# A change to a kernel

A Trainium2 kernel in raw Bass. Each change is traced through the code before it is run; then its result is given, and at the end why.

## The inputs

From the reference program:

~~~python
D_MODEL = 1024
BATCH = 1
SEQ = 1024
DEPTH = 2
N_MIXERS = 2
PLE_DIM = 256
EPS = 1e-6
NEG_BIG = -1e30
A_HEADS = 16
A_KV_HEADS = 4
A_GROUP = A_HEADS // A_KV_HEADS
A_HEAD_DIM = D_MODEL // A_HEADS
A_WIDTH = A_HEADS * A_HEAD_DIM
A_KV_WIDTH = A_KV_HEADS * A_HEAD_DIM
A_IN = A_WIDTH + 2 * A_KV_WIDTH + A_WIDTH
WINDOW = 128
BLOCK = 128
B_HEADS = 16
B_NOPE = 64
B_ROPE = 32
B_VDIM = 64
B_WIDTH = B_HEADS * B_VDIM
Q_LORA = 384
KV_LORA = 256
B_IN = Q_LORA + KV_LORA + B_ROPE + B_WIDTH
ROPE_THETA = 10000.0
Q_BLOCK = 128
N_A = (DEPTH + 1) // 2
N_B = DEPTH // 2
DEPTH_2 = 1
SSM_HEADDIM = 64
SSM_HEADS = 16
SSM_INNER = SSM_HEADS * SSM_HEADDIM
SSM_GROUPS = 2
SSM_HPG = SSM_HEADS // SSM_GROUPS
SSM_STATE = 64
CONV_K = 4
CHUNK = 128
CONV_DIM = SSM_INNER + 2 * SSM_GROUPS * SSM_STATE
ATT_HEADS = 8
ATT_HEADDIM = 128
ATT_INNER = ATT_HEADS * ATT_HEADDIM
N_BRANCHES = 2
IN_COLS = int(sum(IN_SPLITS))
_drawn_inputs = setup_inputs
def setup_inputs(seed=0):
    out = dict(first_inputs(seed))
    for name, value in second_inputs(seed + 1).items():
        if name != "x":
            out[name + "_2"] = value
    return out
def setup_inputs(seed=0):
    import zlib
    import numpy as np
    out = dict(_drawn_inputs(seed))
    spreads = {}
    factors = {'norm_g': 4.57,
     'a_sink': 45.376,
     'b_q_norm': 8.0,
     'b_kv_norm': 8.0,
     'ple_norm_g': 4.572,
     'b_ada_2': 7.773,
     'norm_w_2': 4.378,
     'conv_b_2': 25.476,
     'd_skip_2': 38.096,
     'ssm_norm_w_2': 6.324,
     'b_gate_2': 31.485}
    for name, (base, spread) in spreads.items():
        noise = np.random.default_rng([zlib.crc32(name.encode()), seed]).standard_normal(out[name].shape)
        drawn = base * np.exp(spread * noise) if base else spread * noise
        out[name] = __import__('jax').numpy.asarray(drawn.astype(out[name].dtype))
    for name, factor in factors.items():
        out[name] = (out[name] * factor).astype(out[name].dtype)
    return out
~~~

## The kernel

This version passes the check below. Parts that the changes do not touch are left out, as marked.

~~~python
from contextlib import ExitStack
import concourse.bass as bass
from concourse import mybir
F32 = mybir.dt.float32
F32R = mybir.dt.float32r
ALU = mybir.AluOpType
ACT = mybir.ActivationFunctionType
AX = mybir.AxisListType.X
P = 128
T = 1024
H = 512
EPS = 1e-6
# ... lines 13 to 103 left out
        self.at, self.sems, self.count, self.owner, self.last, self.seen = {}, {}, {}, {}, {}, {}
# ... lines 105 to 109 left out
    def up(self, e, name, *key, by=1):
        what = name[2:] if name[:2] in ("a ", "b ", "c ") else name.split("/")[0]
        s = self.sem(what)
        assert self.owner.setdefault(what, id(e)) == id(e), name
        self.count[what] += by
        assert (name, *key) not in self.at, (name, *key)
        self.at[(name, *key)] = (what, self.count[what])
        self.last[id(e)] = (what, self.count[what])
        return s, by
    def landed(self, e, name, *key):
        return self.up(e, name, *key, by=16)
    def wait_ge(self, e, *event):
        if self.table is None:
            return
        name, value = self.table[event]
        if self.seen.get((id(e), name), 0) < value:
            self.seen[id(e), name] = value
            e.wait_ge(self.sem(name), value)
# ... lines 128 to 134 left out
        self.at[key] = self.last[id(e)]
def program(nc, io, table):
    xT, pT, wflat, wada, vecs, rows, cst, abias, tabs, out = io
    stack = ExitStack()
    with stack:
        on = Flow(nc, stack, table)
        pe, dv, ac, po, sp = nc.tensor, nc.vector, nc.scalar, nc.gpsimd, nc.sync
# ... lines 142 to 144 left out
        for it in PLAN:
            WOFF.append(WOFF[-1] + P * block_width(it))
        BLK = {}
        for i, it in enumerate(PLAN):
# ... lines 149 to 152 left out
        def at(off, shape, dt=F32):
            names[0] += 1
            return nc.alloc_sbuf_tensor_at(f"t{names[0]}", shape, dt, offset=off)
# ... lines 156 to 163 left out
        def region(off):
            c = [off]
            def f(shape, dt=F32):
                c[0] += size(shape)
                assert c[0] <= 229344, c[0] - 229344
                return at(c[0] - size(shape), shape, dt)
            return f
        def half(hf):
            return slice(hf * H, hf * H + H)
        ps = stack.enter_context(nc.psum_tensor("ps", [P, 8, H], F32))
# ... lines 174 to 180 left out
        ident, tri = csb[:, 0, :], csb[:, 1, :]
        idr = sb([P, P], F32R)
        mnr = sb([P, P], F32R)
        ones = sb([P, P])
# ... lines 185 to 190 left out
        ada = sb([P, 24])
# ... lines 192 to 194 left out
        OO = UO + 65536
# ... lines 196 to 211 left out
        freed = [[] for _ in range(8)]
        turn = {}
        def next_bank(*bs):
            turn[bs] = turn.get(bs, -1) + 1
            return bs[turn[bs] % len(bs)]
        def wait_bank(b):
            for event in freed[b]:
                on.wait_ge(pe, *event)
        def low(i):
# ... lines 221 to 235 left out
        def w_lo(e, i):
            if i < NW and e is (dv if low(i) == "wlo_dv" else po):
                n = block_width(PLAN[i])
                on.wait_ge(e, "whi", i)
                e.tensor_tensor(wlo[i % 2][:, 0:n], raw[i % 2][:, 0:n], whi[i % 2][:, 0:n], ALU.subtract) \
                    .then_inc(*on.up(e, low(i), i))
# ... lines 242 to 245 left out
        def mm(o, l, r, start, stop):
            return pe.matmul(o, l, r, start=start, stop=stop)
# ... lines 248 to 251 left out
        def lin(i, hf, b, hi, lo, need, frees, mid=None):
            nk, m, wh, wl = block(i)
            on.wait_ge(pe, "whi", i)
            on.wait_ge(pe, low(i), i)
# ... lines 256 to 265 left out
        def total(st, hf, b, acc, *need):
# ... lines 267 to 269 left out
            mm(ps[:, b, :], ones[:, :], acc[:, half(hf)], True, True).then_inc(*on.up(pe, "sums/tot", st, hf))
            freed[b] = [("ln", st, hf)]
        def rstd(st, hf, b, acc, n):
            on.wait_ge(ac, "sums/tot", st, hf)
            ac.activation(acc[:, half(hf)], ps[:, b, :], ACT.Ln, bias=eps[:, 0:1], scale=1.0 / n).then_inc(*on.up(ac, "ln", st, hf))
            on.wait_ge(ac, "ln", st, hf)
            ac.activation(acc[:, half(hf)], acc[:, half(hf)], ACT.Exp, scale=-0.5).then_inc(*on.up(ac, "rstd", st, hf))
# ... lines 277 to 283 left out
        bank = {}
        mneg = tmp[0][:, 0:P]
        def setup():
# ... lines 287 to 289 left out
            sp.dma_start(row[:, :], rows[:, 576:592]).then_inc(*on.landed(sp, "cst", 3))
# ... lines 291 to 318 left out
        def stage_a():
            V, Z = BLK["av"], BLK["az"]
# ... lines 321 to 325 left out
            def tensor():
                for k in range(8):
                    for j in range(2):
                        nk, m, wh, wl = block(V[j])
                        on.wait_ge(pe, "whi", V[j])
                        on.wait_ge(pe, low(V[j]), V[j])
# ... lines 332 to 356 left out
            def scalar():
# ... lines 358 to 372 left out
                for n in range(8):
                    for hf in range(2):
                        if hf:
                            w_hi(Z[n] + 2)
                        for q in turns[2 * hf:2 * hf + 2] if n == 0 else ():
# ... lines 378 to 380 left out
                            ac.activation(to, src, ACT.Copy).then_inc(*on.up(ac, "vh", *q))
# ... lines 382 to 386 left out
            def vector():
# ... lines 388 to 407 left out
                for n in range(8):
                    for hf in range(2):
                        for q in turns[2 * hf:2 * hf + 2] if n == 0 else ():
                            on.wait_ge(dv, "vh", *q)
                            hi, to, src = turned(q)
                            dv.tensor_tensor(to, src, hi, ALU.subtract).then_inc(*on.up(dv, "vl", *q))
                        on.wait_ge(dv, "mm", Z[n], hf)
                        to, before = T_z[n, hf]
                        on.wait_ge(dv, *before)
                        dv.tensor_tensor(to, ps[:, bank[Z[n], hf], :], RA[:, half(hf)], ALU.mult).then_inc(*on.up(dv, "zs", "A", n, hf))
                    for c in range(6):
                        to = adacc[:, c * H:(c + 1) * H]
                        on.wait_ge(dv, f"ada{c}", n)
# ... lines 421 to 429 left out
            def sync():
                for i in V:
                    w_load(i + 4)
                for n in range(8):
                    w_load(Z[n] + 4)
                    for k in (0, 1) if n == 0 else (n + 1,):
                        for c in range(6) if k < 8 else ():
# ... lines 437 to 440 left out
                            sp.dma_start(adr[c][:, :], wada[k * P:(k + 1) * P, c * H:(c + 1) * H]).then_inc(*on.landed(sp, f"ada{c}", k))
# ... lines 442 to 452 left out
        def stage_attn_a():
# ... lines 454 to 485 left out
            def ada_sums():
# ... lines 487 to 492 left out
                t.then_inc(*on.up(pe, "sums/ada"))
# ... lines 494 to 538 left out
            def scalar():
                def exps(i):
# ... lines 541 to 546 left out
                    ac.activation(M[:, 12:16], M[:, 12:16], ACT.Exp).then_inc(*on.up(ac, "a exp sink", i))
                def pt_hi(i):
                    for j in range(around(i)[1]):
# ... lines 550 to 553 left out
                        ac.activation(PTh[:, j, :, :], src, ACT.Copy).then_inc(*on.up(ac, "a pT_hi", i, j))
                def project(g):
                    for hf, src, ready in k_pieces(g):
                        if g % 2 == 0:
# ... lines 558 to 562 left out
                            ac.activation(kq2[64 * hf:64 * hf + 64, :], kq[64:128, :], ACT.Copy).then_inc(*on.up(ac, "k2", g, hf))
                        for x in range(2):
# ... lines 565 to 567 left out
                            ac.activation(Kh[64 * x:64 * x + 64, half(hf)], src, ACT.Copy).then_inc(*on.up(ac, "kqh", "k", g, hf, x))
                    for n in range(2):
                        for hf in range(2):
# ... lines 571 to 575 left out
                            for w in range(2):
                                ac.activation(QQ[0:64, 2 * n + w, half(hf)], kq[64 * w:64 * w + 64, :], ACT.Copy).then_inc(*on.up(ac, "kqh", "q", g, n, hf, w))
                for i in range(NA + 3):
                    if i % 8 == 0 and i < NA:
                        project(i // 8)
                        if i == 0:
                            on.wait_ge(ac, "ada", 2)
# ... lines 583 to 593 left out
            def vector():
# ... lines 595 to 629 left out
                def ada_out():
                    on.wait_ge(dv, "sums/ada")
                    dv.tensor_tensor(ada[:, :], ps[:, bank["ada"], 0:24], vec[:, VOFF["bada"]:VOFF["bada"] + 24], ALU.add).then_inc(*on.up(dv, "ada"))
                    on.wait_ge(dv, "ada")
                    dv.scalar_tensor_tensor(gsc[:, :], ada[:, 8:16], 1.0, vec[:, VOFF["nw2"]:VOFF["nw2"] + 8], ALU.add, ALU.mult) \
                        .then_inc(*on.up(dv, "ada", 1))
                    on.wait_ge(dv, "ada", 1)
                    dv.tensor_tensor(gsc[:, :], gsc[:, :], vec[:, VOFF["fng"]:VOFF["fng"] + 8], ALU.mult).then_inc(*on.up(dv, "ada", 2))
# ... lines 638 to 670 left out
                def pt_lo(i):
                    for j in range(around(i)[1]):
                        on.wait_ge(dv, "a pT_hi", i, j)
                        src = ps[:, (6, 0, 1)[j], :].rearrange("p (r q) -> p r q", r=4)
                        dv.tensor_tensor(PTl[:, j, :, :], src, PTh[:, j, :, :], ALU.subtract).then_inc(*on.up(dv, "a pT_lo", i, j))
                for i in range(NA + 3):
                    if i % 8 == 0 and i < NA:
                        project(i // 8)
                        if i == 0:
                            ada_out()
                            on.wait_ge(dv, "ada", 2)
# ... lines 682 to 698 left out
            def gpsimd():
# ... lines 700 to 705 left out
                for i in range(NA + 3):
                    if i % 8 == 0 and i < NA:
# ... lines 708 to 710 left out
                        if i == 0:
                            on.wait_ge(po, "ada", 2)
# ... lines 713 to 731 left out
            def og_hi(k, hf):
                on.wait_ge(ac, "U free", "pe")
                on.wait_ge(ac, "a og", 8 * (k // 2) + 4 * hf + 3, 1)
                ac.activation(Uh[:, k, half(hf)], OG[:, k, half(hf)], ACT.Copy).then_inc(*on.up(ac, "uh", "O", k, hf))
            def og_lo(e, k, hf):
                name = low_of(og_order, k, hf)
                if e is (dv if name == "ul" else po):
                    on.wait_ge(e, "uh", "O", k, hf)
                    e.tensor_tensor(Ul[:, k, half(hf)], OG[:, k, half(hf)], Uh[:, k, half(hf)], ALU.subtract).then_inc(*on.up(e, name, "O", k, hf))
# ... lines 741 to 809 left out
        def stage_ple(j, st, nxt):
# ... lines 811 to 814 left out
            steps, rows_done, had = [], [], set()
# ... lines 816 to 844 left out
            def vector():
                on.wait_ge(dv, "p_hi", j, 0)
                dv.tensor_tensor(Pl[:, 0, :], praw[0][:, :], Ph[:, 0, :], ALU.subtract).then_inc(*on.up(dv, "p_lo", j, 0))
# ... lines 848 to 897 left out
            def scalar():
                for k in range(2):
                    on.wait_ge(ac, f"p{k}", j)
                    ac.activation(Ph[:, k, :], praw[k][:, :], ACT.Copy).then_inc(*on.up(ac, "p_hi", j, k))
# ... lines 902 to 914 left out
            def gpsimd():
                on.wait_ge(po, "p_hi", j, 1)
                po.tensor_tensor(Pl[:, 1, :], praw[1][:, :], Ph[:, 1, :], ALU.subtract).then_inc(*on.up(po, "p_lo_po", j, 1))
# ... lines 918 to 970 left out
        def rope_gpsimd(ta, tb, hi, lo, key):
# ... lines 972 to 977 left out
            po.tensor_tensor(lo, ta[64:96], hi, ALU.subtract).then_inc(*on.up(po, "roped", *key, 2))
            on.settled(po)
        def stage_b():
            LQ, LK, LR, Z = BLK["bq"], BLK["bkv"], BLK["brope"][0], BLK["bz"]
# ... lines 982 to 990 left out
            every = tuple(range(8))
# ... lines 992 to 1041 left out
            def normed(w, C, T_, gain):
                name = "c" + w
                for hf in range(2):
                    for k in range(last[w] + 1):
# ... lines 1046 to 1050 left out
                        if k < 2:
                            on.wait_ge(dv, name + "_hi", k, hf)
                            dv.tensor_tensor(C[1][:, k, half(hf)], to, C[0][:, k, half(hf)], ALU.subtract).then_inc(*on.up(dv, name + "_lo", k, hf))
            def normed_hi(w, C, T_):
                name = "c" + w
                for hf in range(2):
                    rstd(w, hf, bank[w, hf], acc_of[w], dim[w])
                    for k in range(last[w] + 1):
                        on.wait_ge(ac, name, k, hf)
                        ac.activation(C[0][:, k, half(hf)], T_[k, hf][0], ACT.Copy).then_inc(*on.up(ac, name + "_hi", k, hf))
# ... lines 1061 to 1090 left out
            def gpsimd():
# ... lines 1092 to 1095 left out
                for hf in range(2):
                    on.wait_ge(po, "cq_hi", 2, hf)
                    po.tensor_tensor(CQ[1][:, 2, half(hf)], T_q[2, hf][0], CQ[0][:, 2, half(hf)], ALU.subtract).then_inc(*on.up(po, "cq_lo_po", 2, hf))
# ... lines 1099 to 1123 left out
        def stage_attn_b():
# ... lines 1125 to 1214 left out
            def scalar():
# ... lines 1216 to 1219 left out
                for i in range(NI + 4):
                    if 3 <= i < NI + 3:
                        for c in range(2):
# ... lines 1223 to 1226 left out
                            ac.activation(to, src, ACT.Copy).then_inc(*on.up(ac, "b pT_hi", i - 3, c))
                    if 1 <= i < NI + 1:
# ... lines 1229 to 1234 left out
                        ac.activation(Pm[u][:, :], o, ACT.Exp, bias=bm[:, c0:c0 + 1], accum_out=bm[:, c0 + 1:c0 + 2]).then_inc(*on.up(ac, "b exp", i - 1))
                    if i >= 5 and i % 2:
# ... lines 1237 to 1241 left out
                        ac.activation(t[vr, 0:256], ps[64:128, 6, 0:256], ACT.Copy).then_inc(*on.up(ac, "b out_lo", p))
# ... lines 1243 to 1250 left out
            def pair_ac(r, s):
                if s < 2:
# ... lines 1253 to 1257 left out
                    ac.activation(vb[s][:, :], ps[:, bank[HV[r], s], :], ACT.Copy).then_inc(*on.up(ac, "vb", r, s))
                else:
# ... lines 1260 to 1263 left out
                    ac.activation(to, src, ACT.Copy).then_inc(*on.up(ac, "b v_hi", r, s - 2))
# ... lines 1265 to 1271 left out
            def head_ac(h, s):
                hf = s % 2
                if s < 2:
# ... lines 1275 to 1279 left out
                    ac.activation(Qs[h % 2][0][0:64, half(hf)], ps[0:64, bank[HQ[h], hf], :], ACT.Copy, scale=B_SCALE).then_inc(*on.up(ac, "q_hi", h, hf))
                else:
# ... lines 1282 to 1287 left out
                    ac.activation(Ks[h % 2][0][0:64, half(hf)], src, ACT.Copy).then_inc(*on.up(ac, "k_hi", h, hf))
                    if h % 2 == 0:
                        if h:
                            on.wait_ge(ac, "k_lo", h - 1, hf)
                        ac.activation(RA[64 * hf:64 * hf + 64, 0:H], ps[64:128, bank[HK[h // 2], hf], :], ACT.Copy).then_inc(*on.up(ac, "b k2", h, hf))
            def vector():
# ... lines 1294 to 1298 left out
                for i in range(NI + 4):
                    if 3 <= i < NI + 3:
                        for c in range(2):
                            on.wait_ge(dv, "b pT_hi", i - 3, c)
                            to, src = turned(i - 3, c, 1)
                            dv.tensor_tensor(to, src, turned(i - 3, c, 0)[0], ALU.subtract).then_inc(*on.up(dv, "b pT_lo", i - 3, c))
# ... lines 1305 to 1331 left out
            def pair_dv(r, s):
                if s >= 2:
                    to, src = v_turned(r, s - 2, 1)
                    on.wait_ge(dv, "b v_hi", r, s - 2)
                    dv.tensor_tensor(to, src, v_turned(r, s - 2, 0)[0], ALU.subtract).then_inc(*on.up(dv, "b v_lo", r, s - 2))
            def head_dv(h, s):
# ... lines 1338 to 1344 left out
                else:
                    src, _ = k_source(h, hf)
                    on.wait_ge(dv, "k_hi", h, hf)
                    dv.tensor_tensor(Ks[h % 2][1][0:64, half(hf)], src, Ks[h % 2][0][0:64, half(hf)], ALU.subtract).then_inc(*on.up(dv, "k_lo", h, hf))
# ... lines 1349 to 1395 left out
        def stage_split_b():
# ... lines 1397 to 1400 left out
            for k, hf in order:
                ready(ac, k, hf)
                ac.activation(Uh[:, k, half(hf)], OG[:, k, half(hf)], ACT.Copy).then_inc(*on.up(ac, "uh", "P", k, hf))
            for e in (dv, po):
                after(e, "end attn B")
                for k, hf in order:
                    name = low_of(order, k, hf)
                    if e is (dv if name == "ul" else po):
                        on.wait_ge(e, "uh", "P", k, hf)
                        e.tensor_tensor(Ul[:, k, half(hf)], OG[:, k, half(hf)], Uh[:, k, half(hf)], ALU.subtract).then_inc(*on.up(e, name, "P", k, hf))
# ... lines 1411 to 1419 left out
        X = region(OO)
        XS = X([P, 8, T])
        BT, CT = X([P, T]), X([P, T])
        XDT = X([P, 8, H])
        BK = X([P, 8, P])
        CB = X([P, 8, P])
        PS = X([P, 8, H])
        MLO = OO + 32768 + 8192 + 16384 + 4096 + 4096 + 16384
        ML = [X([P, T]) for _ in range(2)]
        CP = [X([P, T]), at(YO + 61440, [P, T])]
# ... lines 1430 to 1439 stand in the diff
            rows_ = [(k, hf) for hf in range(2) for k in range(8)]
            T_ = tmps([((k, hf), ("ul", "C", k, hf)) for k, hf in rows_])
            for hf in range(2):
                for st, acc in (("D", RB), ("C", RC)):
                    b = bank[st, hf] = next_bank(*every)
                    total(st, hf, b, acc, ("acc", st, 7, hf))
                    freed[b] = [("norm/both", hf)]
            def vector():
                for hf in range(2):
                    rb, rc = RB[:, half(hf)], RC[:, half(hf)]
                    on.wait_ge(dv, "sums/tot", "C", hf)
# ... lines 1451 to 1462 left out
                for k in range(8):
                    for hf in range(2):
                        h = hT[:, k, half(hf)]
                        on.wait_ge(dv, "rstd", "D", hf)
                        dv.scalar_tensor_tensor(h, h, v("fng", k), RB[:, half(hf)], ALU.mult, ALU.mult).then_inc(*on.up(dv, "x2 out", k, hf))
            def low_part(k, hf):
                on.wait_ge(dv, "uh", "C", k, hf)
                dv.scalar_tensor_tensor(Ul[:, k, half(hf)], T_[k, hf][0], ada[:, k:k + 1], Uh[:, k, half(hf)], ALU.add, ALU.subtract) \
                    .then_inc(*on.up(dv, "ul", "C", k, hf))
            def scalar():
                for hf in range(2):
                    on.wait_ge(ac, "norm/both", hf)
                    ac.activation(RC[:, half(hf)], RC[:, half(hf)], ACT.Ln, bias=eps[:, 1:2], scale=1.0 / T).then_inc(*on.up(ac, "ln", "C", hf))
# ... lines 1476 to 1481 stand in the diff
                    ac.activation(Uh[:, k, half(hf)], T_[k, hf][0], ACT.Identity, bias=ada[:, k:k + 1]).then_inc(*on.up(ac, "uh", "C", k, hf))
                for hf in range(2):
                    ac.activation(RB[:, half(hf)], RB[:, half(hf)], ACT.Ln, bias=eps[:, 0:1], scale=1.0 / (T * EPS)).then_inc(*on.up(ac, "ln", "D", hf))
                for hf in range(2):
                    on.wait_ge(ac, "ln", "D", hf)
                    ac.activation(RB[:, half(hf)], RB[:, half(hf)], ACT.Exp, scale=-0.5).then_inc(*on.up(ac, "rstd", "D", hf))
            def sync():
                for k in range(8):
                    on.wait_ge(sp, "x2 out", k, 1)
                    sp.dma_start(x2d[k], hT[:, k, :]).then_inc(*on.landed(sp, "x2d", k))
            vector()
            scalar()
# ... lines 1494 to 1500 stand in the diff
            XB, DTF = BLK["xbc"], BLK["dtf"][0]
            T_d = tmps([(hf, ("sums/dt T", 0)) for hf in range(2)])
            def dst(n):
                return XS[:, n, :] if n < 8 else (BT, CT)[n - 8][:, :]
            def tensor():
                for q, n in enumerate(X_ORDER):
# ... lines 1507 to 1510 left out
                    for hf in range(2):
                        bank[XB[q], hf] = lin(XB[q], hf, next_bank(*every), Uh, Ul, need_c, [("conv in", q, hf)])
            def step_sizes():
                for hf in range(2):
                    bank[DTF, hf] = lin(DTF, hf, next_bank(*every), Uh, Ul, need_c, [("dt", hf)])
                b = bank["dt"] = next_bank(*every)
                wait_bank(b)
                for hf in range(2):
                    on.wait_ge(pe, "dt", hf)
                    for c in range(4):
                        t = pe.transpose(ps[:, b, (4 * hf + c) * 24:(4 * hf + c + 1) * 24], T_d[hf][0][0:24, c * P:(c + 1) * P], ident[0:24, 0:24])
                t.then_inc(*on.up(pe, "sums/dt T", 0))
                freed[b] = [("steps/soft", 0)]
            def cumsums():
# ... lines 1525 to 1536 stand in the diff
                        softplus()
                    if n == 4:
                        sums()
                    w = VOFF["cw"] + 4 * n
                    for hf in range(2):
                        to, x = dst(n)[:, half(hf)], xin[n % 2]
# ... lines 1543 to 1546 left out
                        on.wait_ge(dv, "steps/xin zero")
# ... lines 1548 to 1552 left out
            def softplus():
                n = [0]
                def done(ins):
                    ins.then_inc(*on.up(dv, "steps/soft", n[0]))
                    on.wait_ge(dv, "steps/soft", n[0])
                    n[0] += 1
                S, E, D, Q = s_[:, :], e_[:, :], d_[:, :], q_[:, :]
                on.wait_ge(dv, "sums/dt T", 0)
                on.wait_ge(dv, "rw")
                done(dv.tensor_tensor(S, ps[:, bank["dt"], 0:192], rw[:, 0:192], ALU.add))
                done(dv.tensor_tensor(S, S, rw[:, 192:384], ALU.mult))
                done(dv.tensor_scalar(E, S, -1.0, None, ALU.mult))
                done(dv.tensor_tensor(E, E, S, ALU.min))
                on.wait_ge(dv, "steps_exp/soft", 0)
                done(dv.tensor_scalar(D, E, 2.0, None, ALU.add))
                done(dv.reciprocal(D, D))
                done(dv.tensor_tensor(E, E, D, ALU.mult))
                done(dv.tensor_tensor(D, E, E, ALU.mult))
                done(dv.tensor_scalar(Q, D, 1.0 / 17, None, ALU.mult))
                for m in (15, 13, 11, 9, 7, 5, 3):
                    done(dv.scalar_tensor_tensor(Q, Q, 1.0 / m, D, ALU.add, ALU.mult))
                done(dv.scalar_tensor_tensor(Q, Q, 1.0, E, ALU.add, ALU.mult))
# ... lines 1575 to 1581 stand in the diff
                dv.tensor_copy(tot[:, :], ps[:, bank["cum"], 192:384]).then_inc(*on.up(dv, "steps/cum out", 1))
                on.wait_ge(dv, "steps/cum out", 1)
                dv.tensor_tensor(dec[:, :, :], tv[:, :, 0:16], nv[:, :, 0:16], ALU.add).then_inc(*on.up(dv, "steps/cum dec"))
                dv.memset(noff[:, 0, :], 0.0).then_inc(*on.up(dv, "steps/noff", 0))
# ... lines 1586 to 1591 stand in the diff
                        for hf in range(2):
                            if hf:
                                w_hi(DTF + 2)
                            to, before = T_d[hf]
                            on.wait_ge(ac, "mm", DTF, hf)
                            on.wait_ge(ac, *before)
                            ac.activation(to[0:24], ps[0:24, bank[DTF, hf], :], ACT.Copy).then_inc(*on.up(ac, "dt", hf))
# ... lines 1599 to 1606 stand in the diff
                        ac.activation(dec[:, :, :], dec[:, :, :], ACT.Exp).then_inc(*on.up(ac, "steps_exp/cum", 1))
                    for hf in range(2):
                        if hf:
                            w_hi(XB[q] + 2)
                        on.wait_ge(ac, "mm", XB[q], hf)
                        earlier = [p for p in range(q) if X_ORDER[p] % 2 == n % 2]
                        if earlier:
                            on.wait_ge(ac, "conv", earlier[-1], 1, 3)
                        ac.activation(xin[n % 2][:, 3 + hf * H:3 + hf * H + H], ps[:, bank[XB[q], hf], :], ACT.Copy).then_inc(*on.up(ac, "conv in", q, hf))
# ... lines 1616 to 1623 left out
            def sync():
                for q, n in enumerate(X_ORDER):
                    if n == 2:
                        on.wait_ge(sp, "ul", "C", 7, 1)
                        on.wait_ge(sp, "x2 out", 7, 1)
                        sp.dma_start(rw[:, :], rows[:, 0:576]).then_inc(*on.landed(sp, "rw"))
# ... lines 1630 to 1637 left out
        def stage_ssd():
# ... lines 1639 to 1654 left out
            T_ = tmps(users)
            sbank = {}
            def everything_in(e):
                on.wait_ge(e, "xb", X_ORDER[-1], 1)
                on.wait_ge(e, "steps_exp/cum", 1)
# ... lines 1660 to 1666 stand in the diff
                    on.wait_ge(pe, "xb", 8, 1)
                    transpose4(ps[:, b, :], BT[:, half(c2)]).then_inc(*on.up(pe, "ssd_T/b", c2))
                    freed[b] = [("bk", c2)]
                for g in range(2):
                    rg = slice(64 * g, 64 * g + 64)
                    for c2 in range(2):
                        b = sbank["cb", g, c2] = next_bank(2, 3)
                        wait_bank(b)
                        on.wait_ge(pe, "xb", 9, 1)
                        for c in range(4):
                            cc = slice((4 * c2 + c) * P, (4 * c2 + c + 1) * P)
                            t = mm(ps[:, b, c * P:(c + 1) * P], BT[rg, cc], CT[rg, cc], True, True)
                        t.then_inc(*on.up(pe, "cb", g, c2))
                        freed[b] = [("cb out", g, c2)]
                    segments(8 * g)
                    for c in range(8):
                        b = sbank["xdt", g, c] = next_bank(0, 1, 2, 3, 6, 7)
# ... lines 1684 to 1686 left out
                        for j in range(4):
                            t = pe.transpose(ps[:, b, j * P:(j + 1) * P], XS[:, 4 * g + j, c * P:(c + 1) * P], ident)
                        t.then_inc(*on.up(pe, "ssd_T/x", g, c))
                        freed[b] = [("xdt", g, c)]
                    gate_pe(4 * g, 0)
                    for c in range(7):
                        b = sbank["states", g, c] = next_bank(0, 1, 2, 3)
# ... lines 1694 to 1697 left out
                        freed[b] = [("state", g, c, 1)]
# ... lines 1699 to 1706 left out
                            gate_pe(t, hf)
                on.ends(pe, "end ssd", "pe")
            def gate_pe(t, hf):
                bank[ZS[t], hf] = lin(ZS[t], hf, next_bank(6, 7), Uh, Ul, need_c, [("zs_silu", "C", t, hf)])
            def segments(h):
# ... lines 1712 to 1721 stand in the diff
                rg = slice(64 * g, 64 * g + 64)
                cols = slice(P * (t % 4), P * (t % 4) + P)
                on.wait_ge(pe, "state", g, 6, 1)
                for hf in range(2):
                    wait_bank(hf)
                    for c in range(4):
                        cc = 4 * hf + c
                        x = mm(ps[:, hf, c * P:(c + 1) * P], PS[rg, cc, cols], CT[rg, cc * P:(cc + 1) * P], True, True)
                    x.then_inc(*on.up(pe, "y earlier", t, hf))
                    freed[hf] = [("y decayed", t, hf)]
            def own_chunk(h):
# ... lines 1733 to 1735 left out
                for hf in range(2):
                    b = 2 + hf
                    wait_bank(b)
                    for c in range(4):
                        cc = 4 * hf + c
                        x = mm(ps[vr, b, c * P:(c + 1) * P], XDT[:, cc, 64 * r:64 * r + 64], ML[h % 2][:, cc * P:(cc + 1) * P], True, True)
                    x.then_inc(*on.up(pe, "y", h, hf))
                    freed[b] = [("y own", h // 2, hf)] if h % 2 else []
            def vector():
                everything_in(dv)
                for g in range(2):
                    for c2 in range(2):
                        on.wait_ge(dv, "cb", g, c2)
                        src = ps[:, sbank["cb", g, c2], :].rearrange("p (c n) -> p c n", c=4)
                        dv.tensor_tensor(CB[:, 4 * c2:4 * c2 + 4, :], src, tri.unsqueeze(1).to_broadcast([P, 4, P]), ALU.mult) \
                            .then_inc(*on.up(dv, "cb out", g, c2))
                    weigh_dv(8 * g)
                    for c in range(8):
# ... lines 1754 to 1757 left out
                        dv.tensor_tensor(XDT[:, c, :].rearrange("p (h n) -> p h n", h=8), src, spv[:, c, 8 * g:8 * g + 8].unsqueeze(2).to_broadcast([P, 8, 64]), ALU.mult) \
# ... lines 1759 to 1761 left out
                    for c in range(7):
                        nx = PS[rg, c + 1, :]
                        on.wait_ge(dv, "state", g, c - 1, 1)
                        dv.tensor_tensor(nx.rearrange("p (h n) -> p h n", h=8), PS[rg, c, :].rearrange("p (h n) -> p h n", h=8),
                                         etot[rg, c, 8 * g:8 * g + 8].unsqueeze(2).to_broadcast([64, 8, 64]), ALU.mult).then_inc(*on.up(dv, "state", g, c, 0))
# ... lines 1767 to 1780 left out
            def pair_out(t):
                for hf in range(2):
                    y, E = XS[:, t, half(hf)], CP[t % 2][:, half(hf)]
                    on.wait_ge(dv, "y earlier", t, hf)
                    on.wait_ge(dv, "decay in", 2 * t + 1, hf)
# ... lines 1786 to 1804 left out
            def weigh_dv(h):
                g, M = h // 8, ML[h % 2]
                for hf in range(2):
                    on.wait_ge(dv, "seg", h, hf)
                    if h >= 2:
                        on.wait_ge(dv, "y", h - 2, 1)
                    for c in range(4):
                        cc = 4 * hf + c
# ... lines 1813 to 1817 left out
            def scalar():
                everything_in(ac)
                for c2 in range(2):
                    on.wait_ge(ac, "ssd_T/b", c2)
                    ac.activation(BK[:, 4 * c2:4 * c2 + 4, :].rearrange("p c n -> p (c n)"), ps[:, sbank["bk", c2], :], ACT.Copy).then_inc(*on.up(ac, "bk", c2))
# ... lines 1823 to 1850 left out
            def weigh_ac(h):
                M, E, vr = ML[h % 2], CP[h // 2 % 2], slice(64 * (h % 2), 64 * (h % 2) + 64)
                for hf in range(2):
                    on.wait_ge(ac, "segs", h, hf)
                    ac.activation(M[:, half(hf)], M[:, half(hf)], ACT.Exp).then_inc(*on.up(ac, "l exp", h, hf))
                    if h >= 4:
                        on.wait_ge(ac, "y out", h // 2 - 2, hf)
                    ac.activation(E[vr, half(hf)], ps[vr, 4 + hf, :], ACT.Exp).then_inc(*on.up(ac, "decay in", h, hf))
            def gpsimd():
                everything_in(po)
                for g in range(2):
                    for c in range(7):
# ... lines 1863 to 1865 left out
                        po.tensor_tensor(to.rearrange("p (h n) -> p h n", h=8), XDT[:, c, :].rearrange("p (h n) -> p h n", h=8),
                                         dec[:, c, 8 * g:8 * g + 8].unsqueeze(2).to_broadcast([P, 8, 64]), ALU.mult).then_inc(*on.up(po, "xd", g, c))
# ... lines 1868 to 1954 left out
        Y = region(YO)
# ... lines 1956 to 1959 left out
        Pf = [Y([P, T])] + [at(TMPO + 4096 * i, [P, T]) for i in range(2)]
# ... lines 1961 to 1963 left out
        def stage_attn_c():
# ... lines 1965 to 1976 left out
            def tensor():
                for n in range(8):
                    for hf in range(2):
                        bank[FZ[n], hf] = lin(FZ[n], hf, next_bank(0, 1, 2, 3), Uh, Ul, need_c, [("z", "C", n, hf)])
                for s in range(8):
                    head(0, s, next_bank(4, 5, 6, 7))
# ... lines 1983 to 2002 left out
            def head(h, s, b):
                if parts[s]:
                    W, hf = parts[s]
                    frees = {id(FQ): [("fq_lo", h, hf)], id(FK): [("fk_lo", h, hf)], id(FV): [("vf", h, hf)]}[id(W)]
                    bank[W[h], hf] = lin(W[h], hf, b, Uh, Ul, need_c, frees)
                else:
# ... lines 2009 to 2018 stand in the diff
                s, w = h % 2, i % 2
                nk, qs = width(i), slice(b * P, b * P + P)
                for x in [2 * w] if b < 4 else [2 * w, 2 * w + 1]:
                    wait_bank(x)
                    freed[x] = [("c max", i)]
# ... lines 2024 to 2029 left out
            def turn_p(i):
                b, w = i % 8, i % 3
                for x in [4] if b < 4 else [4, 5]:
                    wait_bank(x)
                    freed[x] = [("c pT_hi", i), ("c pT_lo", i)]
                on.wait_ge(pe, "c probs_dv", i)
                for j in range(b + 1):
                    t = pe.transpose(ps[:, 4 + j // 4, (j % 4) * P:(j % 4 + 1) * P], Pf[w][:, j * P:(j + 1) * P], ident)
                t.then_inc(*on.up(pe, "c pT", i))
            def turn_v(h, c):
# ... lines 2040 to 2042 left out
                freed[5] = [("c v_hi", h, c), ("c v_lo", h, c)]
            def values(p):
# ... lines 2045 to 2054 left out
                freed[6] = [("c og", p)]
            def scalar():
# ... lines 2057 to 2064 left out
                for i in range(NF + 4):
                    if 3 <= i < NF + 3:
# ... lines 2067 to 2070 left out
                        ac.activation(to, src, ACT.Copy).then_inc(*on.up(ac, "c pT_hi", i - 3))
                    if 1 <= i < NF + 1:
                        nk, S, c0 = width(i - 1), Pf[(i - 1) % 3], 4 * ((i - 1) % 4)
                        on.wait_ge(ac, "c shift", i - 1)
                        ac.activation(S[:, 0:nk], S[:, 0:nk], ACT.Exp, bias=fm[:, c0 + 1:c0 + 2], accum_out=fm[:, c0 + 2:c0 + 3]) \
                            .then_inc(*on.up(ac, "c exp", i - 1))
                    if i < NF and i % 8 in (3, 4):
# ... lines 2078 to 2081 left out
                        ac.activation(Vfh[:, 4 * c:4 * c + 4, :], ps[:, 5, :].rearrange("p (a m) -> p a m", a=4), ACT.Copy).then_inc(*on.up(ac, "c v_hi", h, c))
# ... lines 2083 to 2093 left out
            def head_ac(h, s):
                if parts[s]:
# ... lines 2096 to 2100 left out
                    if W is FV:
                        if h:
                            on.wait_ge(ac, "c vT", h - 1, 1)
                        ac.activation(Vf[:, half(hf)], src, ACT.Copy).then_inc(*on.up(ac, "vf", h, hf))
# ... lines 2105 to 2107 left out
                    if W is FQ:
                        ac.activation(Qf[h % 2][0][:, half(hf)], src, ACT.Copy, scale=C_SCALE).then_inc(*on.up(ac, "fq_hi", h, hf))
                    else:
                        ac.activation(Kf[h % 2][0][:, half(hf)], src, ACT.Copy).then_inc(*on.up(ac, "fk_hi", h, hf))
                else:
                    hf = s - 6
                    on.wait_ge(ac, "sums/f", h, hf)
                    if h >= 2:
                        on.wait_ge(ac, "c max", 8 * (h - 2) + 7)
                    for c in range(4):
                        cc = 4 * hf + c
# ... lines 2119 to 2121 left out
            def vector():
# ... lines 2123 to 2126 left out
                for i in range(NF + 4):
# ... lines 2128 to 2134 left out
                    if 3 <= i < NF + 3:
                        on.wait_ge(dv, "c pT_hi", i - 3)
                        to, src = turned(i - 3, PFl)
                        dv.tensor_tensor(to, src, turned(i - 3, PFh)[0], ALU.subtract).then_inc(*on.up(dv, "c pT_lo", i - 3))
# ... lines 2139 to 2195 left out
        def stage_merge():
# ... lines 2197 to 2224 left out
            def scalar():
                for k, hf in order:
                    on.wait_ge(ac, "c og", 4 * k + 2 * hf + 1)
                    ac.activation(OS[0][:, k, half(hf)], OG[:, k, half(hf)], ACT.Copy).then_inc(*on.up(ac, "uh", "A2", k, hf))
# ... lines 2229 to 2244 left out
            def merged_hi(k, hf):
                on.wait_ge(ac, "U free C", "pe")
                on.wait_ge(ac, "merged", k, hf)
                ac.activation(Uh[:, k, half(hf)], OG[:, k, half(hf)], ACT.Copy).then_inc(*on.up(ac, "uh", "M", k, hf))
            def merged_lo(e, k, hf):
                name = low_of(order_m, k, hf)
                if e is (dv if name == "ul" else po):
                    on.wait_ge(e, "uh", "M", k, hf)
                    e.tensor_tensor(Ul[:, k, half(hf)], OG[:, k, half(hf)], Uh[:, k, half(hf)], ALU.subtract).then_inc(*on.up(e, name, "M", k, hf))
            def split_lo(e):
                for k, hf in order:
                    name = low_of(order, k, hf)
                    if e is (dv if name == "ul" else po):
                        on.wait_ge(e, "uh", "A2", k, hf)
                        e.tensor_tensor(OS[1][:, k, half(hf)], OG[:, k, half(hf)], OS[0][:, k, half(hf)], ALU.subtract).then_inc(*on.up(e, name, "A2", k, hf))
# ... lines 2260 to 2309 left out
        def stage_end():
# ... lines 2311 to 2321 left out
            def vector():
                after(dv, "end merge", of=("pe", "ac", "po"))
                for n in range(8):
                    for hf in range(2):
# ... lines 2326 to 2328 left out
                        dv.scalar_tensor_tensor(y, ps[:, bank[CO[n], hf], :], ada[:, 16 + n:17 + n], y, ALU.mult, ALU.add).then_inc(*on.up(dv, "res", n, hf))
# ... lines 2330 to 2377 left out
def build(nc, xT, pT, wflat, wada, vecs, rows, cst, abias, tabs, out):
    aps = (xT, pT, wflat, wada, vecs, rows, cst, abias, tabs)
    draft = type(nc)("TRN2", target_bir_lowering=False, num_devices=1)
    io = [draft.dram_tensor(f"in_{n}", a.shape, F32, kind="ExternalInput").ap() for n, a in enumerate(aps)]
    io.append(draft.dram_tensor("out0", out.shape, F32, kind="ExternalOutput").ap())
    program(nc, (*aps, out), program(draft, io, None))
def kernel(**inputs):
# ... lines 2385 to 2411 left out
    rows = np.ascontiguousarray(np.broadcast_to(r, (P, r.size)))
# ... lines 2413 to 2432 left out
~~~

## The check

Each version is built for the chip and then run in the instruction-level simulator with its race detector on. The run must end, and the outputs must be finite and agree with the reference within bounds. A version can fail by a data race, a semaphore race, a deadlock, NaN or inf, wrong values, a read of memory that it has not written, or a refusal by the build. The simulator fills memory that was never written with NaN and refuses most reads of bytes that still belong to an earlier tile.

## Change 1, to the kernel above

~~~diff
--- before.py
+++ after.py
@@ -1430,10 +1430,11 @@
         xin = [at(MLO, [P, 3 + T]), at(MLO + 4128, [P, 3 + T])]
         rw = X([P, 576])
         s_, e_, d_, q_, sp_ = (X([P, 192]) for _ in range(5))
-        nacs, tot = X([P, 192]), X([P, 192])
+        AF, tot = rw[:, 384:576], d_
+        nacs = X([P, 192])
         dec, etot = X([P, 8, 16]), X([P, 8, 16])
-        Z = region(229344 - 1024)
-        AF, noff = Z([P, 192]), Z([P, 8, 8])
+        Z = region(229344 - 4096 - 384)
+        noff, pick, SG = Z([P, 8, 8]), Z([64, 24], F32R), at(229344 - 4096, [64, T], F32R)
         every = tuple(range(8))
         need_c = lambda k, hf: [("uh", "C", k, hf), ("ul", "C", k, hf)]
         def stage_norm():
@@ -1476,6 +1477,7 @@
                 for hf in range(2):
                     on.wait_ge(ac, "ln", "C", hf)
                     ac.activation(RC[:, half(hf)], RC[:, half(hf)], ACT.Exp, scale=-0.5).then_inc(*on.up(ac, "rstd", "C", hf))
+                on.wait_ge(ac, "ada")
                 for k, hf in rows_:
                     on.wait_ge(ac, "norm/h", k, hf)
                     on.wait_ge(ac, "end ple", 1, "pe")
@@ -1494,7 +1496,6 @@
             sync()
         stage_norm()
         spv = sp_[:, :].rearrange("p (c h) -> p c h", c=8)
-        afv = AF[:, :].rearrange("p (c h) -> p c h", c=8)
         nv = nacs[:, :].rearrange("p (c h) -> p c h", c=8)
         tv = tot[:, :].rearrange("p (c h) -> p c h", c=8)
         def stage_conv():
@@ -1525,12 +1526,22 @@
                 b = bank["cum"] = next_bank(*every)
                 wait_bank(b)
                 on.wait_ge(pe, "steps/decay")
-                mm(ps[:, b, 0:192], tri, AF[:, :], True, True)
-                mm(ps[:, b, 192:384], ones[:, :], AF[:, :], True, True).then_inc(*on.up(pe, "sums/cum"))
+                mm(ps[:, b, 0:192], tri, AF, True, True)
+                mm(ps[:, b, 192:384], ones[:, :], AF, True, True).then_inc(*on.up(pe, "sums/cum"))
                 freed[b] = [("steps/cum out", 1)]
+                for hf in range(2):
+                    b = bank["seg", hf] = next_bank(*every)
+                    wait_bank(b)
+                    for c in range(4):
+                        cc = 4 * hf + c
+                        t = mm(ps[0:24, b, c * P:(c + 1) * P], AF[:, 24 * cc:24 * cc + 24], tri, True, True)
+                    t.then_inc(*on.up(pe, "sums/seg rows", hf))
+                    freed[b] = [("steps/seg low", hf)]
             def vector():
                 for i in range(2):
                     z = dv.memset(xin[i][:, 0:3], 0.0)
+                dv.memset(SG[:, :], 0.0)
+                dv.tensor_tensor(pick[:, :], ident[0:64, 0:24], ident[0:64, 32:56], ALU.add)
                 z.then_inc(*on.up(dv, "steps/xin zero"))
                 for q, n in enumerate(X_ORDER):
                     if n == 2:
@@ -1575,7 +1586,7 @@
                 done(dv.tensor_scalar(S, S, 0.0, None, ALU.max))
                 done(dv.scalar_tensor_tensor(sp_[:, :], Q, 2.0, S, ALU.mult, ALU.add))
                 on.wait_ge(dv, "steps_exp/soft", 1)
-                dv.scalar_tensor_tensor(AF[:, :], AF[:, :], -1.0, sp_[:, :], ALU.mult, ALU.mult).then_inc(*on.up(dv, "steps/decay"))
+                dv.scalar_tensor_tensor(AF, AF, -1.0, sp_[:, :], ALU.mult, ALU.mult).then_inc(*on.up(dv, "steps/decay"))
             def sums():
                 on.wait_ge(dv, "sums/cum")
                 dv.tensor_scalar(nacs[:, :], ps[:, bank["cum"], 0:192], -1.0, None, ALU.mult).then_inc(*on.up(dv, "steps/cum out", 0))
@@ -1586,6 +1597,9 @@
                 for c in range(1, 8):
                     on.wait_ge(dv, "steps/noff", c - 1)
                     dv.tensor_tensor(noff[:, c, :], noff[:, c - 1, :], tv[:, c - 1, 16:24], ALU.subtract).then_inc(*on.up(dv, "steps/noff", c))
+                for hf in range(2):
+                    on.wait_ge(dv, "steps_exp/seg high", hf)
+                    dv.tensor_tensor(SG[32:56, half(hf)], ps[0:24, bank["seg", hf], :], SG[0:24, half(hf)], ALU.subtract).then_inc(*on.up(dv, "steps/seg low", hf))
             def scalar():
                 for q, n in enumerate(X_ORDER):
                     if n == 2:
@@ -1599,8 +1613,12 @@
                         on.wait_ge(ac, "steps/soft", 3)
                         ac.activation(e_[:, :], e_[:, :], ACT.Exp).then_inc(*on.up(ac, "steps_exp/soft", 0))
                         on.wait_ge(ac, "rw")
-                        ac.activation(AF[:, :], rw[:, 384:576], ACT.Exp).then_inc(*on.up(ac, "steps_exp/soft", 1))
+                        ac.activation(AF, AF, ACT.Exp).then_inc(*on.up(ac, "steps_exp/soft", 1))
                     if n == 4:
+                        for hf in range(2):
+                            on.wait_ge(ac, "sums/seg rows", hf)
+                            on.wait_ge(ac, "steps/xin zero")
+                            ac.activation(SG[0:24, half(hf)], ps[0:24, bank["seg", hf], :], ACT.Copy).then_inc(*on.up(ac, "steps_exp/seg high", hf))
                         on.wait_ge(ac, "steps/cum out", 1)
                         ac.activation(etot[:, :, :], tv[:, :, 0:16], ACT.Exp).then_inc(*on.up(ac, "steps_exp/cum", 0))
                         on.wait_ge(ac, "steps/cum dec")
@@ -1660,7 +1678,7 @@
                 on.wait_ge(e, "steps/noff", 7)
             def tensor():
                 on.wait_ge(pe, "steps_exp/cum", 1)
-                on.wait_ge(pe, "steps/noff", 7)
+                on.wait_ge(pe, "steps/seg low", 1)
                 for c2 in range(2):
                     b = sbank["bk", c2] = next_bank(0, 1)
                     wait_bank(b)
@@ -1712,10 +1730,7 @@
                 for hf in range(2):
                     b = 4 + hf
                     wait_bank(b)
-                    for c in range(4):
-                        lh = afv[:, 4 * hf + c, h:h + 1].to_broadcast([P, P])
-                        t = mm(ps[:, b, c * P:(c + 1) * P], lh, tri, True, True)
-                    t.then_inc(*on.up(pe, "seg", h, hf))
+                    mm(ps[:, b, :], pick[:, h:h + 1].to_broadcast([64, P]), SG[:, half(hf)], True, True).then_inc(*on.up(pe, "seg", h, hf))
                     freed[b] = [("decay in", h, hf)]
             def earlier_chunks(t):
                 g = t // 4
@@ -2009,10 +2024,7 @@
                     hf = s - 6
                     bank["f", h, hf] = b
                     wait_bank(b)
-                    for c in range(4):
-                        lh = afv[:, 4 * hf + c, 16 + h:17 + h].to_broadcast([P, P])
-                        t = mm(ps[:, b, c * P:(c + 1) * P], lh, tri, True, True)
-                    t.then_inc(*on.up(pe, "sums/f", h, hf))
+                    mm(ps[:, b, :], pick[:, 16 + h:17 + h].to_broadcast([64, P]), SG[:, half(hf)], True, True).then_inc(*on.up(pe, "sums/f", h, hf))
                     freed[b] = [("fb", h, hf)]
             def scores(i):
                 h, b = divmod(i, 8)
~~~

### Trace

1. Hunks in order.
 - Buffers: `AF` becomes `rw[:, 384:576]` and `tot` becomes `d_`. `noff`, `pick` and `SG` sit at the top of SBUF.
 - `stage_norm`: ScalarE gains a wait on `"ada"`.
 - The view `afv` goes.
 - `cumsums`: eight [24,128] matmuls into two rotating banks, with events `sums/seg rows` and `steps/seg low`.
 - `vector` in `stage_conv`: memset of `SG` and build of `pick`.
 - `softplus`: the decay is spelled with the new `AF`.
 - `sums`: VectorE writes `SG[32:56]`.
 - `scalar`: the exponential is in place, and ScalarE writes `SG[0:24]`.
 - `stage_ssd` `tensor`: the wait on `steps/noff` 7 becomes `steps/seg low` 1.
 - `segments` and the `f` sums: four fp32 matmuls become one F32R matmul with K=64.

2. Space at the top. `Z` starts at 229344-4096-384 = 224864. `noff` takes 256 bytes to 225120 and `pick` 96 to 225216. `SG` runs from 225248 to 229344. These three do not overlap.

3. Does X reach 224864? From `OO`:
 - `XS` 32768, `BT`/`CT` 8192, `XDT` 16384, `BK` 4096, `CB` 4096 and `PS` 16384 make 81920.
 - `ML` 8192 and `CP[0]` 4096 make 94208.
 - `rw` 2304, five scratch tensors 3840, `nacs` 768 and `dec`/`etot` 1024 make 102144, which is 768 less than before.

 `OO` must be at most 122720. The definition of `UO` is left out, so the total cannot be formed. No printed line shows an overlap.

4. Who else uses 225120 to 228320 while `SG` lives, up to the last `sums/f` of attention C? `Y = region(YO)` and its members are mostly left out. Nothing printed lands there.

5. `AF` inside `rw`. The row DMA lands under `"rw"`. ScalarE waits for it, then runs `ac.activation(AF, AF, ACT.Exp)`. VectorE waits for `steps_exp/soft` 1 and multiplies in place. `softplus` reads only columns 0:192 and 192:384, and the raw 384:576 had one reader, this exponential. PE waits for `steps/decay`. No reader wants the old values.

6. `tot` inside `d_`. The last uses of D are the polynomial steps in `softplus`, each followed by its own wait in `done`. `tot` is written in `sums`, after `sums/cum`, which follows `steps/decay`. Its readers are `dec`, `noff` and the `etot` exponential, all after `steps/cum out` 1. D is dead by then.

7. Is the arithmetic the same? Take chunk cc=5: hf=1, c=1, `AF[:, 120:144]` is [128,24] and `tri` is [128,128]. The product is [24,128] at `ps[0:24, b, 128:256]`, whose row h is the running sum of column h. The old broadcast stationary gave that same row on all 128 partitions. Trip cc=0 takes columns 0:24 and cc=7 takes 168:192, the end of 192.

8. Selection. `ident[0:64, 0:24]` has a one at (n, n) and `ident[0:64, 32:56]` a one at (32+n, n). Column h of `pick` therefore adds partitions h and 32+h, the high and low parts. For h=15 these are 15 and 47; for `16 + h` with h=7 they are 23 and 55. The output is [128,512] fp32, exactly one 2 KiB bank, and column order 4*hf+c matches the former slices.

9. Could partitions 24:32 and 56:64 feed NaN through a zero weight? `dv.memset(SG[:, :], 0.0)` covers all 64 partitions before either part is written, so they hold zero.

10. `z.then_inc` is attached to the `xin[1]` memset, issued before the `SG` memset. Does the wait on `steps/xin zero` leave ScalarE racing that memset? Taken alone it does not cover it. ScalarE also waits for `sums/seg rows`. PE produced that after waiting for `steps/decay`, a VectorE increment issued much later, past the chain of `done` waits. The Trainium skill, on the PSUM page, calls the VectorE queue strict FIFO, and its VectorE page says the next op does not start until the pipe empties. It also warns that this drain does not make a back-to-back read-after-write safe. Here dozens of completed, waited-on VectorE instructions lie between, so the ordering holds through `steps/decay`.

11. `pick` has no increment of its own. Its first reader is PE in `segments`, after `steps/seg low` 1, far later on VectorE. It reads `ident`, which was loaded long before. Its two SBUF inputs both start at partition 0, so the mixed-quadrant hang does not arise.

12. Low part. VectorE waits for `steps_exp/seg high` hf, then reads PSUM 0:24 and `SG[0:24]` and writes `SG[32:56]`. That is one PSUM input and one SBUF input, with outputs at a quadrant start. ScalarE's read of the bank is complete by that wait. ScalarE's hf=1 read may overlap VectorE's hf=0 read, but they come from consecutive `next_bank(*every)` calls and so different banks.

13. Bank release. `freed[b] = [("steps/seg low", hf)]` follows both readers, since VectorE has waited for ScalarE. PE cannot overwrite early.

14. Deadlock at n==4? ScalarE first waits for `sums/seg rows` and an old zero event, then writes both high parts, then waits for `steps/cum out` 1. VectorE reaches `cum out`, `dec` and `noff` without the high parts, then waits for them. PE needs only `steps/decay` and earlier banks for `cumsums`. The exact call place of `cumsums` is left out, but `sums` already had to wait for it. No cycle appears.

15. Moved wait in `stage_ssd`. `steps/seg low` 1 is issued on VectorE after `steps/noff` 7 and shares the `steps` semaphore, so its value is higher and covers the dropped wait. It also carries ScalarE's high parts to PE. Attention C inherits this on PE. No later write to `SG` or `pick` is printed.

16. Added `"ada"` wait. VectorE raises it in `ada_out`, and ScalarE already waited for `"ada"` 2 in attention A. `seen` makes it empty or harmless.

17. Operand rules. Both matmul operands are F32R on 64 partitions starting at 0, produced by engine writes into F32R tensors. The high and low split mirrors `Uh`/`Ul`, and `pick` holds exact ones, so precision should stay near fp32. The Trainium skill does not say whether a zero-step F32R stationary or an F32R memset is refused.

18. Weighing. No printed line gives a race, a cycle or a wrong value. The riskiest access is ScalarE's write into `SG[0:24]` against the unsignalled memset. It is closed by `on.wait_ge(ac, "sums/seg rows", hf)` together with PE's `on.wait_ge(pe, "steps/decay")`. What remains is the unseen placement near 225000 and the build's view of the F32R forms. The forecast is that the version passes.

Verdict before the run: it passes the check (chance of passing: 77 in 100).

### Result

The version was refused by the build.

~~~text
AssertionError: memset: ap has dtype dt.float32r, which MEMSET cannot write (the compiler back end fails NEFF generation with NCC_IXCG864, an ISA check); memset a float32 bitcast of the access pattern instead, ap.bitcast(dt.float32), which fills it with the constant's float32 bits (a float32r matmul truncates the low 12 mantissa bits of whatever the tile holds)
  line 2395, in build: program(nc, (*aps, out), program(draft, io, None))
  line 1655, in program: stage_conv()
  line 1651, in stage_conv: vector()
  line 1543, in vector: dv.memset(SG[:, :], 0.0)
~~~

## Why change 1 failed

Another version passed the same check. Against the failing version:

~~~diff
--- before.py
+++ after.py
@@ -1540,7 +1540,8 @@
             def vector():
                 for i in range(2):
                     z = dv.memset(xin[i][:, 0:3], 0.0)
-                dv.memset(SG[:, :], 0.0)
+                on.wait_ge(dv, "x2 out", 7, 1)
+                dv.memset(SG[:, :].bitcast(F32), 0.0)
                 dv.tensor_tensor(pick[:, :], ident[0:64, 0:24], ident[0:64, 32:56], ALU.add)
                 z.then_inc(*on.up(dv, "steps/xin zero"))
                 for q, n in enumerate(X_ORDER):
~~~

The rule comes from the message: MEMSET cannot write an access pattern whose dtype is float32r. The change declares `SG` as `at(229344 - 4096, [64, T], F32R)`, and `vector` in `stage_conv` issues `dv.memset(SG[:, :], 0.0)`. The traceback shows the builder asserting on that line, reached from `program(draft, io, None)`, the draft pass, so the refusal comes before any wait is emitted or any value computed.

The repair line `dv.memset(SG[:, :].bitcast(F32), 0.0)` removes the fault. It writes the same 64 partitions of 4096 bytes through a float32 view. The fill is zero, all bits clear, so the truncation of 12 mantissa bits that the message mentions changes nothing, and partitions 24:32 and 56:64 still hold zero. This is a cure, in the form the message names.

The repair also adds `on.wait_ge(dv, "x2 out", 7, 1)`. It has no part in this refusal. It orders the memset after VectorE's last `x2 out` instruction, likely because `SG` reuses bytes that `stage_norm` still reads, such as `RB`. The address of `RB` is not printed, and no result shown isolates what happens without the wait (not run).

On a chip. The build refuses this version, so no program exists and nothing reaches a chip.

The trace in hindsight. Step 17 held the fault and left it: "The Trainium skill does not say whether a zero-step F32R stationary or an F32R memset is refused." Step 18 then forecast a pass although the question was open. The assumption was that an instruction able to write float32 can write float32r. The printed code had the two facts side by side: the `F32R` in the allocation of `SG`, and a memset on that tile without a bitcast, while the printed memsets of `noff` and `xin` take tensors declared with no `F32R`. Knowledge of the builder's dtype rule would have decided it.

Step 4 searches a narrow range. Its end, 228320, is where the former `Z` began, and the old `AF` and `noff` already held the bytes from there to 229344, though `SG` now writes them at its memset. Its start, 225120, leaves out the new `noff`, which begins at 224864. Step 10 studied only readers and writers that come after the memset; no step asked what earlier instruction still used those bytes. The passing version adds a wait there. Whether a second fault existed is not shown, as the deciding address is left out.

To carry over. When a change gives a tile the dtype float32r, check each instruction that writes it against that dtype, constant fills first: a memset cannot write a float32r access pattern, and the cure the message names is a float32 bitcast of it.
